# A change to a kernel

A Trainium2 kernel in Tile. Each change is traced through the code before it is run; then its result is given, and at the end why.

## The inputs

From the reference program:

~~~python
D_MODEL = 1024
BATCH = 1
SEQ = 256
DEPTH = 2
HEAD_DIM = 64
N_MOBA_HEADS = 8
N_FOX_HEADS = 8
N_ATTN_HEADS = N_MOBA_HEADS + N_FOX_HEADS
ATTN_WIDTH = N_ATTN_HEADS * HEAD_DIM
ROPE_DIMS = HEAD_DIM // 4
ROPE_THETA = 500000.0
MOBA_BLOCK = 256
MOBA_TOPK = 3
MOBA_QCHUNK = 64
FOX_QBLOCK = 128
FOX_BIAS_MEAN = 2.0
D_RNN = 1280
N_RNN_BLOCKS = 10
RNN_BLOCK_W = D_RNN // N_RNN_BLOCKS
CONV_WIDTH = 4
RG_C = 8.0
D_FF = 2816
N_EXPERTS = 8
TOP_K = 2
D_EXPERT = 3584
MOE_BLOCK = 256
N_EVEN_LAYERS = (DEPTH + 1) // 2
N_ODD_LAYERS = DEPTH // 2
NORM_EPS = 1e-6
kernel_name = "hybrid_moba_fox_rglru_moe"
~~~

The reference program's inputs, by name, type and shape:

~~~text
x: float32 [1, 256, 1024]
c: float32 [1, 1024]
w_ada: float32 [2, 1024, 6144]
b_ada: float32 [2, 6144]
norm_g: float32 [2, 4, 1024]
attn_w_in: float32 [1, 1024, 3080]
fox_b_f: float32 [1, 8]
attn_w_out: float32 [1, 1024, 1024]
ffn_w_gate: float32 [1, 1024, 2816]
ffn_w_up: float32 [1, 1024, 2816]
ffn_w_down: float32 [1, 2816, 1024]
lru_w_in: float32 [1, 1024, 2560]
lru_conv_w: float32 [1, 4, 1280]
lru_conv_b: float32 [1, 1280]
lru_w_a: float32 [1, 10, 128, 128]
lru_b_a: float32 [1, 1280]
lru_w_x: float32 [1, 10, 128, 128]
lru_b_x: float32 [1, 1280]
lru_lambda: float32 [1, 1280]
lru_w_out: float32 [1, 1280, 1024]
moe_w_router: float32 [1, 1024, 8]
moe_b_router: float32 [1, 8]
moe_w_gate: float32 [1, 8, 1024, 3584]
moe_w_up: float32 [1, 8, 1024, 3584]
moe_w_down: float32 [1, 8, 3584, 1024]
~~~

## The kernel

This version passes the check below. Parts that the changes do not touch are left out, as marked.

~~~python
from contextlib import ExitStack
import concourse.bass as bass
import concourse.tile as tile
from concourse.bass import ds
from concourse import mybir
from concourse._compat import with_exitstack
F32 = mybir.dt.float32
F32R = mybir.dt.float32r
BF16 = mybir.dt.bfloat16
U32 = mybir.dt.uint32
I32 = mybir.dt.int32
AF = mybir.ActivationFunctionType
# ... lines 13 to 15 left out
P = 128
D = 1024
S = 256
KT = 8
# ... lines 20 to 24 left out
SUB = 1024
# ... lines 26 to 28 left out
WARM = (14, 4, 2)
SM_SPEC = [
    ("ada_b", 96), ("norm_g", 64), ("conv_w", 40), ("conv_b", 10), ("rb_a", 10), ("rb_x", 10),
    ("lam", 10), ("router", 64), ("router_b", 8), ("wf", 64), ("bf", 1),
    ("ident", 128), ("mask", 256), ("utri", 128), ("iota", 128),
# ... lines 34 to 42 left out
def phases(chunks):
    out, prev = [], None
    for u, c in chunks:
        out += [(u, c, 0), (u, c, 1)]
        if prev:
            out.append((*prev, 2))
# ... lines 49 to 55 left out
        spots = [(*chunks[k], 1), (*chunks[k], 2), (*chunks[k + 1], 2)]
        for w in range(3):
            out.insert(out.index(spots[w]) + 1, (1, c, w))
    return out
MOE_PHASES = moe_phases()
C_PHASES = MOE_PHASES[[ph[0] > 3 for ph in MOE_PHASES].index(True):]
def dense_plan():
    def ada(layer, s):
        return [("ada", layer, s, j) for j in range(KT)]
    def mix(main, fill):
        out, nf = [], len(fill) // 2
        nm = len(main) // 2
        done = 0
        for i in range(nm):
            out += main[2 * i:2 * i + 2]
            want = min(nf, -(-(i + 1) * nf * 6 // (nm * 5)))
            while done < want:
                out += fill[2 * done:2 * done + 2]
                done += 1
        return out + fill[2 * done:]
    plan = []
    for i in range(4):
        plan += [("ada", 0, w, 2 * i + j) for w in (1, 0) for j in range(2)]
        plan += [("v", h, i) for h in range(2)]
# ... lines 80 to 86 stand in the diff
    for c in range(6):
        n = 4 if c < 5 else 2
        ffn += [("fg", 4 * c + j) for j in range(n)]
        ffn += [("fu", 4 * c + j) for j in range(n)]
        ffn += [("fd", 4 * c + j) for j in range(n)]
    plan += mix(ffn, ada(1, 1) + ada(1, 0) + ada(1, 2) + ada(1, 4) + ada(1, 3))
    lru = []
    for n in range(10):
        if n in (2, 6):
            lru.append(("ax", n // 4))
        lru.append(("lu", n))
    lru += [("ax", 2)] + [("lg", n) for n in range(10)] + [("lo", n) for n in range(10)]
    a5 = ada(1, 5)
    plan += lru[:20] + a5[:2] + lru[20:24] + a5[2:4] + lru[24:28]
    plan += a5[4:6] + lru[28:30] + a5[6:] + lru[30:] + [("pad",)]
    assert len(plan) % 2 == 0
    return plan
@with_exitstack
def trunk_kernel(ctx, tc, xin, cbc, sm_d, at_d, wd, wm, out, stage=9):
    nc = tc.nc
    ctx.enter_context(tc.manual_schedule())
    V, A, T, G, SY = nc.vector, nc.scalar, nc.tensor, nc.gpsimd, nc.sync
    const = ctx.enter_context(tc.tile_pool(name="const", bufs=1))
    raws = ctx.enter_context(tc.tile_pool(name="raws", bufs=N_RAW))
# ... lines 111 to 113 left out
    def bank(tag, bufs=1, dt=F32, shape=(P, 512)):
        return ps.tile(list(shape), dt, name=tag, tag=tag, bufs=bufs)
    def wbank():
        return bank("B", 4)
    x = const.tile([P, 2, D], F32, name="x")
    sm = const.tile([P, SM_COLS], F32, name="sm")
    pd = ExitStack()
    poolD = pd.enter_context(tc.tile_pool(name="poolD", bufs=1))
    cond = poolD.tile([P, D], F32, name="cond")
    modc = const.tile([P, 96], F32, name="modc")
    mhalf = const.tile([P, 2], F32, name="mhalf")
    G.memset(mhalf, -0.5)
    def C(name):
        o, w = SM[name]
        return sm[:, o:o + w]
    ident = C("ident")
    class Stream:
        def __init__(s, pages, kinds):
# ... lines 132 to 134 left out
            s.raw = {}
# ... lines 136 to 138 left out
            s.free, s.used, s.split = list(range(N_SPLIT)), [], 0
        def load(s):
            while s.dma_at < len(s.pages):
                if s.live < N_RAW:
                    make = None
                    tiles = [raws.tile([P, 2 * SUB], F32, name="raw")]
                    s.live += 1
                elif s.spare:
                    make = s.spare.pop(0)
# ... lines 148 to 150 left out
                src = s.pages[s.dma_at]()
                src = src if len(src.shape) == 2 else src.rearrange("a p c -> p (a c)")
# ... lines 153 to 157 left out
                for i, t in enumerate(tiles):
                    SY.dma_start(t, src[:, i * w:(i + 1) * w])
                s.raw[s.dma_at - 1] = make, subs
        def step(s):
# ... lines 162 to 164 left out
            src = s.raw[page][1][s.at % 2]
            s.at += 1
            whole = kind[-1] == "raw"
            kept = page if s.at % 2 == 0 and kind[-1] in ("raw", "both") else None
            if s.at % 2 == 0 and kept is None:
                s.over(page)
            if whole:
                s.used.append((None, kept))
                s.ready.append((None, None, kind, src))
            elif kind[0] == "ada":
                _, layer, which, j = kind
                col = layer * 48 + which * 8 + j
                V.tensor_tensor_reduce(src, src, cond, 1.0, 0.0, op0=ALU.mult, op1=ALU.add,
                                       accum_out=modc[:, col:col + 1])
            elif kind[0] != "pad":
                i = s.free.pop(0)
                s.used.append((i, kept))
                s.split += 1
                hi, lo = s.pair(i, F32R, ("whi", "wlo"))
                n = 2 if s.at == len(s.kinds) else 1
                for i in range(0, SUB, SUB // n):
                    q = slice(i, i + SUB // n)
                    split(hi[:, q], lo[:, q], src[:, q], s.act)
                s.ready.append((hi, lo, kind, src))
        def over(s, page):
            make = s.raw[page][0]
            if make is None:
                s.live -= 1
            elif 2 * page + 2 < make[1]:
                s.spare.append(make)
            elif len(make) > 2:
                make[3].append(make[2])
        def pair(s, i, dt=F32, names=("raw", "raw")):
            return [hl.tile([P, SUB], dt, name=n, tag=f"{t}{i}") for n, t in zip(names, ("whi", "wlo"))]
        def lend_pair(s, last, then=None):
            i = s.free.pop()
            s.spare.append((lambda: s.pair(i), last, i, s.free if then is None else then))
        def release(s, n):
            for i, page in s.used[:n]:
                if i is not None:
                    s.free.append(i)
                    s.split -= 1
# ... lines 207 to 209 left out
        def fill(s, cap=None, ada=2):
            cap = s.cap if cap is None else cap
            s.load()
            while s.at < len(s.kinds):
# ... lines 214 to 216 left out
                if s.kinds[s.at][-1] == "raw":
# ... lines 218 to 222 left out
                elif s.split >= cap or not s.free:
# ... lines 224 to 226 left out
        def next(s, want=None):
            while not s.ready:
                s.step()
            w = s.ready.pop(0)
            assert want is None or w[2][0] == want, (w[2], want)
            return w
# ... lines 233 to 247 left out
    if stage >= 4:
        for u, c, w in MOE_PHASES:
            for h in range(2):
                i = c * 6 + w * 2 + h
                pages.append((lambda i=i: wm[0:1, i]) if u == 0 else ranked(u - 1, i))
                kinds += [("gud"[w], "raw" if u > 3 else "both" if u == 1 else "split")] * 2
    ws = Stream(pages, kinds)
    def mods(layer, which):
        o = layer * 48 + which * 8
        return modc[:, o:o + 8], C("ada_b")[:, o:o + 8]
    def norm_g(layer, i):
        o = (layer * 4 + i) * 8
        return C("norm_g")[:, o:o + 8]
    def pre_mod(layer, sc, sh, gi, ab=None, c=slice(0, 8)):
        a, b = ab or [const.tile([P, 8], F32, name=n, bufs=1) for n in ("modA", "modB")]
        m, bias = mods(layer, sc)
        V.scalar_tensor_tensor(a[:, c], m[:, c], 1.0, bias[:, c], op0=ALU.add, op1=ALU.add)
        V.tensor_tensor(a[:, c], a[:, c], norm_g(layer, gi)[:, c], op=ALU.mult)
        m, bias = mods(layer, sh)
        V.tensor_tensor(b[:, c], m[:, c], bias[:, c], op=ALU.add)
# ... lines 268 to 270 left out
    def gate_cols(layer, which, gi):
        g = gcol["g"] = tmp.tile([P, 8], F32, name="gcol", bufs=1)
        m, bias = mods(layer, which)
        V.tensor_tensor(g, m, bias, op=ALU.add)
        V.tensor_tensor(g, g, norm_g(layer, gi), op=ALU.mult)
    def gate_steps(pool, tag):
        g = gcol["g"]
        grow = rows["g"] = pool.tile([P, D], F32, name="grow", tag=tag, bufs=1)
        for h in range(2):
            b = wbank()
            for k in range(4):
                T.matmul(b[:, k * P:(k + 1) * P], g[:, h * 4 + k:h * 4 + k + 1].to_broadcast([P, P]),
                         ident, start=True, stop=True)
                yield
            A.activation(grow[:, h * 512:(h + 1) * 512], b, AF.Copy)
    def gate_rows():
        for _ in gate_steps(const, "grow"):
            pass
    def rstd(parts):
        v = tmp.tile([P, 1], F32, name="var", bufs=4)
        V.scalar_tensor_tensor(v, parts[:, 0:1], EPS, parts[:, 1:2], op0=ALU.add, op1=ALU.add)
        r = tmp.tile([P, 1], F32, name="rstd", bufs=4)
        G.tensor_tensor(r, v, mhalf[:, 0:1], op=ALU.pow)
        return r
    def sumsq(src_halves):
        parts = tmp.tile([P, 2], F32, name="parts", bufs=4)
        for h in range(2):
            sq = tmp.tile([P, 512], BF16, name="sq", bufs=1)
            A.activation(sq, src_halves[h], AF.Square, scale=1.0 / 32, accum_out=parts[:, h:h + 1])
        return parts
    def new_xs():
        return const.tile([P, 2, D], F32, name="xs", tag="xs", bufs=1)
    def pre_norm(tt, xs):
        r = rstd(sumsq([x[:, tt, :512], x[:, tt, 512:]]))
        for h in range(2):
            c = slice(h * 512, (h + 1) * 512)
            V.tensor_scalar(xs[:, tt, c], x[:, tt, c], r, None, op0=ALU.mult)
        return r
    def post_norm(tt, y):
        r = rstd(sumsq(y))
        yg = tmp.tile([P, D], F32, name="yg", bufs=1)
# ... lines 312 to 314 left out
        for h in range(2):
            c = slice(h * 512, (h + 1) * 512)
            V.scalar_tensor_tensor(x[:, tt, c], yg[:, c], r, x[:, tt, c], op0=ALU.mult, op1=ALU.add)
    def transposes(xs, tt, banks):
        for k in range(KT):
            T.transpose(banks[k // 2][:, (k % 2) * 256 + tt * P:(k % 2) * 256 + (tt + 1) * P],
                        xs[:, tt, k * P:(k + 1) * P], ident)
    def split(hi, lo, v32, act=False):
        if act:
            A.activation(hi, v32, AF.Copy)
        else:
            V.tensor_copy(hi, v32)
        V.tensor_tensor(lo, v32, hi.bitcast(F32), op=ALU.subtract)
    def new_hT():
        return [const.tile([P, KT, S], F32R, name=n, tag=n, bufs=1) for n in ("hThi", "hTlo")]
    def make_hT(banks, a, b, pool, hT, ks=range(KT), act=False):
        for k in ks:
            v32 = pool.tile([P, S], F32, name="v32", bufs=2)
            A.activation(v32, banks[k // 2][:, (k % 2) * 256:(k % 2) * 256 + 256], AF.Identity,
                         scale=a[:, k:k + 1], bias=b[:, k:k + 1])
            split(hT[0][:, k], hT[1][:, k], v32, act)
        return hT
    def mm3(o, lh, ll, rh, rl, start, stop):
        T.matmul(o, lh, rh, start=start, stop=False)
        T.matmul(o, lh, rl, start=False, stop=False)
        T.matmul(o, ll, rh, start=False, stop=stop)
    def wstat(o, w, hi, lo):
        wh, wl = w[:2]
        for k in range(KT):
            c = slice(k * P, (k + 1) * P)
            mm3(o, wh[:, c], wl[:, c], hi[:, k], lo[:, k], k == 0, k == KT - 1)
    def y_banks():
        return [[bank("y0"), bank("y1")], [bank("t", 2), bank("t", 2)]]
    def down(Y, tt, yh, yl, w, start, stop):
        for h in range(2):
            c = slice(h * 512, (h + 1) * 512)
            mm3(Y[tt][h], yh, yl, w[0][:, c], w[1][:, c], start, stop)
    def warm(b, w, n):
        for _ in range(n):
            T.matmul(b, w[:, :P], w[:, :512], start=True, stop=True)
    def finish(Y, last, nxt):
        for tt in range(2):
            for h in range(2):
                c = slice(h * 512, (h + 1) * 512)
                for i, (w, yh, yl, st) in enumerate(last):
                    mm3(Y[tt][h], yh(tt), yl(tt), w[0][:, c], w[1][:, c], st, i == len(last) - 1)
        for tt in range(2):
            post_norm(tt, Y[tt])
        if not nxt:
# ... lines 364 to 370 stand in the diff
        return banks, rs
    def store():
        SY.dma_start(out.rearrange("(t p) d -> p t d", p=P), x)
# ... lines 374 to 387 stand in the diff
    cosT, sinT, rot = at[:, 0:256], at[:, 256:512], at[:, 512:640]
    SY.dma_start(x, xin.rearrange("(t p) d -> p t d", p=P))
    SY.dma_start(cond, cbc)
    SY.dma_start(sm, sm_d)
    ws.load()
    A.activation(cond, cond, AF.Silu)
    xs = new_xs()
    banks = [wbank() for _ in range(4)]
    for tt in range(2):
        pre_norm(tt, xs)
        transposes(xs, tt, banks)
    ab, hT = None, new_hT()
    hi, lo = hT
    vb = [[bank("y0"), bank("y1")], [bank("t", 2), bank("t", 2)]]
    for i in range(4):
        for _ in range(4):
            ws.step()
        kk = range(2 * i, 2 * i + 2)
        ab = pre_mod(0, 1, 0, 0, ab, slice(2 * i, 2 * i + 2))
        ws.step()
        make_hT(banks, *ab, poolH, hT, kk, True)
        ws.step()
        for h in range(2):
            w = ws.next("v")
            for k in kk:
                c = slice((k % 2) * 512, (k % 2) * 512 + 512)
                for tt in range(2):
                    t = slice(tt * P, tt * P + P)
                    mm3(vb[h][tt], hi[:, k, t], lo[:, k, t], w[0][:, c], w[1][:, c], k == 0, k == 7)
        ws.release(2)
        if i == 2:
            ws.load()
            SY.dma_start(at, at_d)
    ws.fill(2)
# ... lines 422 to 435 stand in the diff
        T.matmul(rb[:, :S], rot, q32, start=True, stop=True)
# ... lines 437 to 457 stand in the diff
        A.activation(e1, e1, AF.Exp, scale=-1.0)
        A.activation(za, za, AF.Exp, scale=-1.0)
        V.tensor_scalar(e2, e1, 1.0, None, op0=ALU.add)
        A.activation(za, za, AF.Ln, bias=1.0)
        A.activation(s8, e2, AF.Ln)
        yield
        V.scalar_tensor_tensor(z, z, 0.0, za, op0=ALU.min, op1=ALU.subtract)
# ... lines 465 to 473 stand in the diff
        V.tensor_tensor(s8, s8, e3, op=ALU.mult)
        V.tensor_tensor(e1, e1, msk, op=ALU.mult)
        V.tensor_tensor(s8, s8, e1, op=ALU.add)
        yield
        V.tensor_scalar(e2, lam, -1.0, 0.0, op0=ALU.mult, op1=ALU.max)
        V.tensor_tensor(s8, s8, e2, op=ALU.add)
# ... lines 480 to 488 stand in the diff
    pend, fox = None, forget()
    for i in range(16):
        w = ws.next()
        kind, j = w[2]
        b = wbank()
        wstat(b[:, :S], w, hi, lo)
        if j < 4:
# ... lines 496 to 502 stand in the diff
        if pend:
            rope(*pend)
        pend = (kind, j) if j < 4 else None
    pb.close()
# ... lines 507 to 542 stand in the diff
        sums = poolB.tile([P, 4], F32, name="sums", bufs=2)
        for hh in range(2):
            for tt in range(2):
                c = slice(0, P) if tt == 0 else slice(P, 384)
                j = hh * 2 + tt
# ... lines 548 to 589 stand in the diff
    probs, outs = {}, {}
    for p in range(10):
        if p == 3:
            gate_cols(0, 2, 1)
        if p == 5:
            gate_rows()
        if p == 7:
            ws.cap = 3
# ... lines 598 to 623 stand in the diff
        return
    pb.close()
    pa.close()
    pa = ExitStack()
    poolH = pa.enter_context(tc.tile_pool(name="poolF", bufs=1))
    hi, lo = make_hT(banks, ma, mb, poolH, new_hT())
    ws.cap = DENSE_AHEAD
    ws.done(1, ada=1)
    Y = y_banks()
    for c in range(6):
        n = 4 if c < 5 else 2
        bs = [wbank() for _ in range(n)]
        acts = []
        for j in range(n):
            w = ws.next("fg")
            wstat(bs[j][:, :S], w, hi, lo)
            ws.done(ada=1 if c < 2 else 2)
        for j in range(n):
            w = ws.next("fu")
            wstat(bs[j][:, S:], w, hi, lo)
            sg = poolH.tile([P, S], F32, name="sg", bufs=2)
            A.activation(sg, bs[j][:, :S], AF.Silu)
            a32 = poolH.tile([P, S], F32, name="a32", bufs=2)
            V.tensor_tensor(a32, sg, bs[j][:, S:], op=ALU.mult)
            ah = poolH.tile([P, S], F32R, name="ah", bufs=5)
            al = poolH.tile([P, S], F32R, name="al", bufs=5)
            split(ah, al, a32, True)
            acts.append((ah, al))
# ... lines 652 to 658 left out
        if c < 5:
            for j in range(n):
                w = ws.next("fd")
                for tt in range(2):
                    down(Y, tt, part(acts[j][0])(tt), part(acts[j][1])(tt), w, c == 0 and j == 0, False)
                ws.done(ada=1 if c < 2 else 2)
        else:
            last = []
            for j in range(n):
                last.append((ws.next("fd"), part(acts[j][0]), part(acts[j][1]), False))
            ma, mb = pre_mod(1, 1, 0, 0)
            banks, _ = finish(Y, last, stage > 2)
    if stage == 2:
# ... lines 672 to 675 left out
    def lend(make, last):
        ws.spare.append((make, len(plan) + 2 * last))
    def spare(tag, w=2 * SUB, pool=None, bufs=1):
        return (pool or poolM).tile([P, w], F32, name="raw", tag=tag, bufs=bufs)
    pa = ExitStack()
    poolR = pa.enter_context(tc.tile_pool(name="poolR", bufs=1))
# ... lines 682 to 684 left out
    hi, lo = make_hT(banks, ma, mb, poolR, new_hT())
    ws.done(len(last))
    ge = poolR.tile([P, N_RNN, S], F32, name="ge")
    cw, cb_ = C("conv_w"), C("conv_b")
    axw = []
    def conv_step(n, b):
        u = b[:, :S]
        cv = conv[:, n]
        A.activation(cv, u, AF.Identity, scale=cw[:, 30 + n:31 + n], bias=cb_[:, n:n + 1])
        for j in (2, 1, 0):
            sft = 3 - j
            V.scalar_tensor_tensor(cv[:, sft:], u[:, :S - sft], cw[:, j * 10 + n:j * 10 + n + 1], cv[:, sft:],
                                   op0=ALU.mult, op1=ALU.add)
    chl = {}
    def conv_split(n):
        ch = poolR.tile([P, S], F32R, name="ch", bufs=2)
        cl = poolR.tile([P, S], F32R, name="cl", bufs=2)
        split(ch, cl, conv[:, n], True)
        chl[n] = ch, cl
    def gates_mm(n):
        w = axw[n // 4]
        b = wbank()
        ch, cl = chl.pop(n)
        for g in range(2):
            c = slice((n % 4) * 256 + g * P, (n % 4) * 256 + g * P + P)
            mm3(b[:, g * S:(g + 1) * S], w[0][:, c], w[1][:, c], ch, cl, True, True)
        return b
    def gates_act(n, b):
        A.activation(rg[n // 5][:, n % 5], b[:, :S], AF.Sigmoid, bias=C("rb_a")[:, n:n + 1])
        ig = poolR.tile([P, S], F32, name="ig", bufs=2)
        A.activation(ig, b[:, S:], AF.Sigmoid, bias=C("rb_x")[:, n:n + 1])
# ... lines 716 to 719 left out
    def recur(g):
        r, a_, c = rg[g], aa[g], conv[:, 5 * g:5 * g + 5]
        A.activation(r, r, AF.Sqrt)
        V.scalar_tensor_tensor(r, a_, 1.0, r, op0=ALU.add, op1=ALU.mult)
        V.tensor_tensor(r, r, c, op=ALU.mult)
        V.memset(a_[:, :, 0:1], 0.0)
        V.tensor_tensor_scan(*[t.rearrange("p n s -> p (n s)") for t in (c, a_, r)], 0.0,
                             op0=ALU.mult, op1=ALU.add)
    def gated(a, z):
# ... lines 729 to 732 left out
        split(*[t[:, a - 5 * g:z - 5 * g] for t in ys[g]], conv[:, a:z], True)
    def exp_tanh(f, dst, scale, g):
        for i in range(5):
            n = 5 * g + i
            A.activation(dst[g][:, i], rg[g][:, i], f, scale=scale[:, n:n + 1])
    def gelu(n):
        A.activation(ge[:, n:n + 2], gbk.pop(n).rearrange("p (a b) -> p a b", a=2), AF.Gelu_apprx_tanh)
# ... lines 740 to 750 left out
    for n in range(2 * N_RNN):
        ws.cap = 5 if n < N_RNN else DENSE_AHEAD
        if n in (2, 6, N_RNN):
            axw.append(ws.next("ax"))
        if n < N_RNN:
            w = ws.next("lu")
            b = wbank()
            wstat(b[:, :S], w, hi, lo)
        else:
            m = n - N_RNN
            w = ws.next("lg")
            if m % 2 == 0:
                b = gbk[m] = wbank()
            wstat(b[:, (m % 2) * S:(m % 2 + 1) * S], w, hi, lo)
# ... lines 765 to 779 left out
    ws.act = True
    if stage > 3:
        lend(lambda: [spare("hThi", pool=const)], 90)
        lend(lambda: [spare("hTlo", pool=const)], 90)
        for _ in range(2):
            ws.lend_pair(len(plan) + 2 * 30)
    gated(8, 10)
    Y = y_banks()
    last = []
    for n in range(N_RNN):
        ws.cap = 5
        w = ws.next("lo")
# ... lines 792 to 794 left out
        if n < 8:
            for tt in range(2):
                down(Y, tt, part(yh)(tt), part(yl)(tt), w, n == 0, False)
# ... lines 798 to 800 left out
        else:
            last.append((w, part(yh), part(yl), False))
# ... lines 803 to 805 left out
    def router(tt, banks):
        t = slice(tt * P, (tt + 1) * P)
        if not tt:
            rsb["h"] = poolR.tile([P, KT, S], F32, name="h32", tag="ge")
        for k in range(KT):
            o = rsb["h"][:, k, t]
            src = banks[k // 2][:, (k % 2) * 256 + tt * P:(k % 2) * 256 + (tt + 1) * P]
            if (k > 5, k % 2)[tt]:
                V.tensor_scalar(o, src, ma[:, k:k + 1], mb[:, k:k + 1], op0=ALU.mult, op1=ALU.add)
# ... lines 815 to 819 left out
    banks, rx = finish(Y, last, stage > 3)
    if stage > 3:
        for tt in range(2):
# ... lines 823 to 831 left out
    poolM = pa.enter_context(tc.tile_pool(name="poolM", bufs=1))
# ... lines 833 to 844 left out
    for tt in range(2):
# ... lines 846 to 849 left out
    for tt in range(2):
# ... lines 851 to 859 left out
    one = poolM.tile([P, 1], BF16, name="one")
# ... lines 861 to 865 left out
    for tt in range(2):
        V.max(m8[:, tt], lg[:, tt])
    for tt in range(2):
# ... lines 869 to 873 left out
    V.tensor_tensor(sel, oh0, wt, op=ALU.add)
# ... lines 875 to 888 left out
    def extra():
        if not rest:
            rest.append(poolM.tile([P, SUB], F32, name="extra", tag="half"))
        return rest[0]
    def gather(items, cols, units, new_bank=lambda: bank("t", 2), taken={}):
# ... lines 894 to 903 left out
        res, spans = [], []
# ... lines 905 to 926 left out
        for k in range(KT):
# ... lines 928 to 938 left out
            for o, n, x2 in spans:
                for q in range(2):
                    j = k - 1 + q
                    A.activation(v[:, q, o:o + n] if x2 else xr[:, j], b[:, q * 256 + o:q * 256 + o + n], AF.Identity,
                                 scale=ma[:, j:j + 1], bias=mb[:, j:j + 1])
# ... lines 944 to 960 left out
    class Unit:
        def __init__(s, rank, weight, kind, base=0):
# ... lines 963 to 967 left out
        def maps(s):
            for i in range(s.tiles):
                m = poolM.tile([P, 2, S], F32, name="map", tag="v32", bufs=1)[:, :, :P]
                for tt in range(2):
                    o, src = m[:, tt], iota
                    if s.packs[i]:
                        o = o.rearrange("p (a b) -> p a b", a=2)
                        src = iota[:, :64].unsqueeze(1).to_broadcast([P, 2, 64])
# ... lines 976 to 1022 left out
        def turn(s, a):
            res = []
            for t in range(s.tiles):
                if t:
                    yield None
                b = bank("t", 2)
                for j in range(4):
                    T.transpose(b[:, j * P:(j + 1) * P], a[t][:, j * P:(j + 1) * P], ident)
                if s.packs[t]:
                    v = poolM.tile([P, 2, S], F32, name="v32", bufs=1)[:, 0]
                    A.activation(v, b[:, :256], AF.Silu)
                    hc = packed_hT()
                    V.tensor_tensor(hc, v, b[:, 256:], op=ALU.mult)
                    res.append(hc)
                else:
                    hh = poolM.tile([P, 512], F32R, name="hTh", bufs=2)
                    hlo = poolM.tile([P, 512], F32R, name="hTl", bufs=2)
                    A.activation(hh, b, AF.Copy)
                    V.tensor_tensor(hlo, b, hh.bitcast(F32), op=ALU.subtract)
                    res.append((hh, hlo))
            yield res
        def down(s, ws_, hT, c, beside, end):
            def piece(yb, w, t, j, first, last):
                if s.packs[t]:
                    m = (0, 2, 1, 3)[j]
                    halves(yb[0], hT[t][:, m * 64:m * 64 + 64], w[3], 512, first, last)
                    return
                for h in range(2):
                    q = slice(h * 512, h * 512 + 512)
                    hh, hlo = hT[t]
                    sl = slice(j * P, (j + 1) * P)
                    mm3(yb[h], hh[:, sl], hlo[:, sl], w[0][:, q], w[1][:, q], first, last)
            if not s.wide:
                if c == 0:
                    s.yb = [bank("y0")] if s.packed else [bank("y0"), bank("y1")]
                for j in range(4):
                    w = ws_.next("d")
                    piece(s.yb, w, 0, j, c == 0 and j == 0, c == N_CH - 1 and j == 3)
                    if j == 3:
                        end()
                    beside(j)
                    ws_.done()
                return
            if c == 0:
                s.ya = [poolM.tile([P, D], F32, name="ya", tag="xhi"), extra()[:, 512:]]
            ww = [ws_.next("d") for _ in range(4)]
            for t in (1, 0):
                yb = [bank("y1")] if t else [wbank(), wbank()]
                for j in range(4):
                    piece(yb, ww[j], t, j, j == 0, j == 3)
                    if not t and j < 3:
                        beside(j)
                        ws_.done()
                for h, b in enumerate(yb):
                    o = s.ya[t][:, h * 512:h * 512 + 512]
                    if c == 0:
                        V.tensor_copy(o, b)
                    else:
                        V.tensor_tensor(o, o, b, op=ALU.add)
            end()
            beside(3)
            ws_.done()
    class Moe:
# ... lines 1086 to 1122 left out
        def turn(s, t):
            t[2] = True
            h = next(t[3])
            if h:
                s.hT[t[0], t[1]] = h
                s.turns.remove(t)
# ... lines 1129 to 1132 left out
        def down(s, u, c, hT, beside):
            if c == 0 and not u.wide:
                s.drain(s.late)
            def end():
                if c == N_CH - 1:
                    if len(u.pt) < u.tiles:
                        s.drain(s.tasks)
                    s.drain(s.late)
                    s.late.append(s.scatter(u))
                    s.tick()
            u.down(s.ws, hT, c, beside, end)
# ... lines 1144 to 1177 left out
        def finish(s, close):
            s.drain(s.tasks)
            for ready in s.late.pop(0):
                if ready:
                    next(close)
            s.drain([close])
# ... lines 1184 to 1188 left out
    for _ in prep:
# ... lines 1190 to 1199 left out
    pr = poolM.tile([P, 2, 7], F32, name="pr")
    wtr = poolM.tile([P, 2, 7], F32, name="wtr")
    jk = poolM.tile([P, 8], F32, name="jk")
    def ranks():
# ... lines 1204 to 1208 left out
        for tt in range(2):
# ... lines 1210 to 1223 left out
        V.tensor_reduce(over, srt, axis=AX.X, op=ALU.max)
        V.tensor_scalar(over, over, 0.0, None, op0=ALU.max)
        V.tensor_copy(overi, over)
        yield
        V.tensor_tensor(ohr, iota8.unsqueeze(1).to_broadcast([P, 7, 8]),
                        permf[:, 0:7].unsqueeze(2).to_broadcast([P, 7, 8]), op=ALU.is_equal)
        prod = poolM.tile([P, 512], F32, name="sg", bufs=2)[:, :112]
        prod = prod.rearrange("p (t r e) -> p t r e", t=2, r=7)
        for src, dst in ((p1, pr), (wt, wtr)):
            V.tensor_tensor(prod, src.unsqueeze(2).to_broadcast([P, 2, 7, 8]),
                            ohr.unsqueeze(1).to_broadcast([P, 2, 7, 8]), op=ALU.mult)
            V.tensor_reduce(dst, prod, axis=AX.X, op=ALU.add)
# ... lines 1236 to 1238 left out
    units = [unit0] + [Unit(column(pr, r), column(wtr, r), "ABBCCCC"[r]) for r in range(7)]
    def quad():
        return [(column(pr, r), 64, 0) for r in range(3, 7)]
# ... lines 1242 to 1246 left out
    pair = [(column(pr, r), P, 0) for r in (1, 2)]
    both = [(column(pr, 0), n, b) for n, b in ((P, 0), (64, P), (64, P + 64))]
# ... lines 1249 to 1259 left out
    def preload():
        for tt in range(2):
            for h, q in enumerate(cols):
                if tt and h:
                    yield
                b = units[7].sums[tt][h] = wbank()
                T.matmul(b, ident, total["acc"][:, tt, q], start=True, stop=False)
                yield
    cols = [slice(0, 512), slice(512, 1024)]
    units[7].sums = [[None] * 2 for _ in range(2)]
    plan[7, 6, 1] = [preload()]
    for ph in MOE_PHASES:
        if ph == (7, 3, 0):
            gate_cols(1, 5, 3)
            moe.tasks.append(gate_steps(const, "hThi"))
            flag = nc.values_load(overi[0:1, 0:1], min_val=0, max_val=S)
        if ph == (4, 0, 0):
            ws.free.append(place.pop())
            lent = 0
            lend(lambda: [spare("hThi", pool=const)], 300)
        if ph[0] > 3 and lent < 4 and ws.free:
            ws.lend_pair(len(pages) * 2)
            lent += 1
        moe.tasks += plan.get(ph, [])
        ws.cap = 4 if ph in C_PHASES else N_SPLIT
        moe.phase(units[ph[0]], *ph[1:], ph == MOE_PHASES[-2])
    res = const.tile([P, 2, D], F32, name="res", tag="hTlo")
    def closing(y):
        rs = []
        for tt in range(2):
            parts = sumsq(y[tt])
            for h, q in enumerate(cols):
                V.tensor_tensor(res[:, tt, q], y[tt][h], rows["g"][:, q], op=ALU.mult)
            rs.append(rstd(parts))
            yield
        for tt in range(2):
            for q in cols:
                V.scalar_tensor_tensor(res[:, tt, q], res[:, tt, q], rs[tt], x[:, tt, q], op0=ALU.mult, op1=ALU.add)
                SY.dma_start(out[tt * P:(tt + 1) * P, q], res[:, tt, q])
    acc = total["acc"]
    moe.finish(closing(units[7].sums))
    for tt in range(2):
        for h, q in enumerate(cols):
            A.activation(acc[:, tt, q], units[7].sums[tt][h], AF.Copy)
    with tc.If(flag > 0):
# ... lines 1305 to 1307 left out
        V.tensor_scalar(capv, iota8, 0.0, float(P), op0=ALU.is_equal, op1=ALU.mult)
        for r in range(7):
            V.tensor_scalar(tt8, ohr[:, r], float(CAPS[r]), None, op0=ALU.mult)
            V.tensor_tensor(capv, capv, tt8, op=ALU.add)
        for tt in range(2):
            V.tensor_tensor(p1[:, tt], p1[:, tt], capv, op=ALU.subtract)
# ... lines 1314 to 1317 left out
        xsp[:] = [poolM.tile([P, 2, D], F32R, name=n, tag=n) for n in ("xhi", "xlo")]
        for tt in range(2):
            r = rstd(sumsq([x[:, tt, :512], x[:, tt, 512:]]))
            for h in range(2):
                q = slice(h * 512, (h + 1) * 512)
                z = poolM.tile([P, 512], F32, name="sg", bufs=2)
                V.tensor_scalar(z, x[:, tt, q], r, None, op0=ALU.mult)
                split(xsp[0][:, tt, q], xsp[1][:, tt, q], z, True)
        with tc.For_i(0, N_EXP) as e:
            V.tensor_scalar(tt8, iota8, ctr, None, op0=ALU.is_equal)
            V.tensor_scalar(ctr, ctr, 1.0, None, op0=ALU.add)
            for tt in range(2):
                for q, src in ((0, p1), (1, wt)):
                    V.tensor_tensor_reduce(jk, src[:, tt], tt8, 1.0, 0.0, op0=ALU.mult, op1=ALU.add,
                                           accum_out=ro[:, tt, q:q + 1])
            un = Unit(column(ro, 0), column(ro, 1), "B")
            for _ in gather([(un.rank, P, 0), (column(zero, 0), P, 0)], [0], [un]):
                pass
            for _ in un.maps():
# ... lines 1337 to 1339 left out
            for u, c, w in order:
                for h in range(2):
                    pg.append(lambda c=c, w=w, h=h: wm[ds(e, 1), c * 6 + w * 2 + h])
                    kd += [("gud"[w], "split")] * 2
            m = Moe(Stream(pg, kd), False)
            for ph in order:
                m.phase(un, *ph[1:])
# ... lines 1347 to 1349 left out
def dense_pieces(i):
    import numpy as np
    ada = i["w_ada"]
    win, wo = i["attn_w_in"][0], i["attn_w_out"][0]
    fg, fu, fd = i["ffn_w_gate"][0], i["ffn_w_up"][0], i["ffn_w_down"][0]
    lin, lout = i["lru_w_in"][0], i["lru_w_out"][0]
    ax = np.zeros((12, 2, P, P), lin.dtype)
    ax[:10, 0] = i["lru_w_a"][0]
    ax[:10, 1] = i["lru_w_x"][0]
    ax = ax.reshape(3, 8, P, P).transpose(0, 2, 1, 3).reshape(3, P, SUB)
    def ks(w, j):
        return w[:, j * P:(j + 1) * P].reshape(KT, P, P).transpose(1, 0, 2).reshape(P, SUB)
    def rows(w, j):
        return w[j * P:(j + 1) * P]
    def piece(kind):
        k = kind[0]
        if k == "ada":
            _, layer, s, j = kind
            c = s * D + j * P
            return ada[layer][:, c:c + P].T
        if k == "v":
            _, h, q = kind
            w = win[q * 256:(q + 1) * 256, 2048 + h * 512:2048 + (h + 1) * 512]
            return w.reshape(2, P, 512).transpose(1, 0, 2).reshape(P, SUB)
# ... lines 1374 to 1377 left out
        if k == "wo":
            return rows(wo, kind[1])
# ... lines 1380 to 1389 left out
        if k == "lo":
# ... lines 1391 to 1393 left out
        return np.zeros((P, SUB), lin.dtype)
    plan = dense_plan()
    out = np.empty((len(plan) // 2, P, 2, SUB), lin.dtype)
    for n, kind in enumerate(plan):
        out[n // 2, :, n % 2] = piece(kind)
    return out.reshape(len(plan) // 2, P, 2 * SUB)
def layout(i):
    import numpy as np
    f = np.float32
    def cols(a):
        a = np.asarray(a)
        return a.reshape(-1, P).T
    sm = np.zeros((P, SM_COLS), f)
    def put(name, v):
        o, w = SM[name]
        sm[:v.shape[0], o:o + w] = v
    put("ada_b", cols(i["b_ada"]))
    put("norm_g", cols(i["norm_g"]))
    put("conv_w", cols(i["lru_conv_w"]))
    put("conv_b", cols(i["lru_conv_b"]))
    put("rb_a", cols(i["lru_b_a"]))
    put("rb_x", cols(i["lru_b_x"]))
    put("lam", cols(i["lru_lambda"]))
# ... lines 1417 to 1423 stand in the diff
    put("mask", np.concatenate([np.zeros((P, P), f), tri], axis=1))
    put("utri", (ar[:, None] < ar[None, :]).astype(f))
    put("iota", np.broadcast_to(ar.astype(f) + 1, (P, P)))
    put("caps", np.broadcast_to(np.array(CAPS + [P], f), (P, 8)))
    put("fold", np.concatenate([np.eye(64, dtype=f)] * 2))
    put("iota8", np.broadcast_to(np.arange(8, dtype=f), (P, 8)))
    at = np.zeros((P, 640), f)
    half = 8
    inv = np.power(f(500000.0), -np.arange(half, dtype=f) / f(half)).astype(f)
    ang = (np.arange(S, dtype=f)[:, None] * inv[None, :]).astype(f)
    cos, sin = np.cos(ang.astype(np.float64)).astype(f), np.sin(ang.astype(np.float64)).astype(f)
    at[:, 0:256] = 1.0
    for hh in range(2):
        for d in range(half):
            for o, sg in ((0, -1.0), (half, 1.0)):
                r = hh * 64 + o + d
                at[r, 0:256] = cos[:, d]
                at[r, 256:512] = sin[:, d]
                src = hh * 64 + (half - o) + d
                at[src, 512 + r] = sg
    mg = i["moe_w_gate"][0].reshape(8, 4, 2, P, N_CH, 512)
    mu = i["moe_w_up"][0].reshape(8, 4, 2, P, N_CH, 512)
    md = i["moe_w_down"][0].reshape(8, N_CH, 2, 2, P, D)
    wm = np.empty((8, N_CH, 3, 2, P, 2, SUB), f)
    for n, w in enumerate((mg, mu)):
        t = w.transpose(0, 4, 1, 3, 2, 5).reshape(8, N_CH, 2, 2, P, SUB)
        wm[:, :, n] = t.transpose(0, 1, 2, 4, 3, 5)
    wm[:, :, 2] = md.transpose(0, 1, 2, 4, 3, 5)
    wm = wm.reshape(8, N_CH * 6, P, 2 * SUB)
    return {
        "x": np.ascontiguousarray(i["x"][0]),
        "c": np.ascontiguousarray(np.broadcast_to(i["c"].reshape(1, D), (P, D))),
# ... lines 1456 to 1458 left out
def kernel(**inputs):
    import numpy as np
    import concourse.bacc as bacc
    from concourse.bass_utils import run_bass_kernel_spmd
    laid = layout({k: np.asarray(v) for k, v in inputs.items()})
    nc = bacc.Bacc("TRN2", target_bir_lowering=False, num_devices=1)
    arrays, args = {}, []
    for name in _INS:
        a = laid[name]
        arrays[f"in_{name}_dram"] = a
        args.append(nc.dram_tensor(f"in_{name}_dram", a.shape, mybir.dt.from_np(a.dtype),
                                   kind="ExternalInput").ap())
    args.append(nc.dram_tensor("out_0_dram", (S, D), F32, kind="ExternalOutput").ap())
# ... lines 1472 to 1474 left out
    return r.results[0]["out_0_dram"].reshape(1, S, D)
~~~

## The check

Each version is built for the chip and then run in the instruction-level simulator with its race detector on. The run must end, and the outputs must be finite and agree with the reference within bounds. A version can fail by a data race, a semaphore race, a deadlock, NaN or inf, wrong values, a read of memory that it has not written, or a refusal by the build. The simulator fills memory that was never written with NaN and refuses most reads of bytes that still belong to an earlier tile. Tile gives a tile its slot at its first write; tiles of one tag take their slots in the order in which the code first writes them, while other ready work may be reordered; a deadlock over slots is found when the kernel is built. The race detector takes semaphore waits and drains, with what follows from them, as order. Queue order serves between TensorE's matmuls and transposes, except in the row-tile case below; on another engine it does not order a compute instruction's write after an earlier compute instruction's read, whatever the distance. It also counts as data races, when nothing orders them, two engines on one PSUM bank and 32-partition quadrant, reads included; two matmuls from different row tiles of one tiling mode into one bank and quadrant; and two Pool instructions in which different Q7 cores both read or both write the same 16 partitions, the cores being counted from each operand's start partition. A wait on an engine's compute instruction covers its earlier compute instructions. Most reads of SBUF or PSUM bytes last written under another tensor's name are refused, padding included.

## Change 1, to the kernel above

~~~diff
--- before.py
+++ after.py
@@ -80,7 +80,7 @@
     att = []
     for h in range(8):
         att += [("q", h), ("k", h)]
-    att += [("wo", p) for p in range(8)]
+    att += [("wo", p, "raw") for p in range(8)]
     late = ada(0, 2) + ada(0, 4) + ada(0, 3) + ada(0, 5)
     plan += att[:8] + mix(att[8:16], late[:8]) + mix(att[16:], late[8:])
     ffn = []
@@ -364,7 +364,7 @@
             return None, None
         rs = []
         xs, banks = new_xs(), [wbank() for _ in range(4)]
-        warm(banks[3], last[-1][0][0], WARM[0])
+        warm(banks[3], last[-1][0][0] if last else hi[:, 0:4].rearrange("p k s -> p (k s)"), WARM[0])
         for tt in range(2):
             rs.append(pre_norm(tt, xs))
             transposes(xs, tt, banks)
@@ -374,14 +374,12 @@
     pa = ExitStack()
     poolA = pa.enter_context(tc.tile_pool(name="poolA", bufs=1))
     qk, qk32 = {}, {}
-    for j in range(2, 8):
+    for j in range(8):
         for kind in "qk":
-            qk[kind, j] = [poolA.tile([P, S], F32R, name=f"{kind}{n}{j}") for n in ("hi", "lo")]
-    vhi = poolA.tile([P, 2, D], F32R, name="vhi")
-    vlo = poolA.tile([P, 2, D], F32R, name="vlo")
-    id8 = poolA.tile([8, 8], F32R, name="id8")
-    c8h = poolA.tile([8, S], F32R, name="c8h")
-    c8l = poolA.tile([8, S], F32R, name="c8l")
+            qk[kind, j] = poolA.tile([P, S], F32, name=f"{kind}{j}")
+    v32 = poolA.tile([P, 2, D], F32, name="vall")
+    idsel = poolA.tile([P, 8], F32, name="idsel")
+    c8 = poolA.tile([P, S], F32, name="c8")
     pb = ExitStack()
     poolH = pb.enter_context(tc.tile_pool(name="poolH", bufs=1))
     at = poolH.tile([P, 640], F32, name="at")
@@ -422,14 +420,19 @@
     for h in range(2):
         c = slice(h * 512, h * 512 + 512)
         for tt in range(2):
-            A.activation(vhi[:, tt, c], vb[h][tt], AF.Copy)
-        for tt in range(2):
-            V.tensor_tensor(vlo[:, tt, c], vb[h][tt], vhi[:, tt, c].bitcast(F32), op=ALU.subtract)
+            if h:
+                V.tensor_copy(v32[:, tt, c], vb[h][tt])
+            else:
+                A.activation(v32[:, tt, c], vb[h][tt], AF.Copy)
     ws.fill()
-    wf_hi = poolH.tile([P, 64], F32R, name="wf_hi")
-    wf_lo = poolH.tile([P, 64], F32R, name="wf_lo")
-    split(wf_hi, wf_lo, C("wf"))
-    V.tensor_copy(id8, ident[:8, :8])
+    wf_hi = poolH.tile([P, KT, 72], F32R, name="wf_hi")
+    wf_lo = poolH.tile([P, KT, 72], F32R, name="wf_lo")
+    for t in (wf_hi, wf_lo):
+        V.memset(t[:, :, 8:64].bitcast(F32), 0.0)
+    for o in (0, 64):
+        split(wf_hi[:, :, o:o + 8], wf_lo[:, :, o:o + 8], C("wf").rearrange("p (k e) -> p k e", k=KT))
+    V.tensor_tensor(idsel, ident[:, 0:8], ident[:, 64:72], op=ALU.add)
+    G.memset(c8, 0.0)
     def rope(kind, j):
         q32 = qk32.pop((kind, j))
         rb = wbank()
@@ -437,21 +440,19 @@
         t2 = poolH.tile([P, S], F32, name="rt2", bufs=2)
         V.tensor_tensor(t2, rb[:, :S], sinT, op=ALU.mult)
         G.tensor_tensor(q32, q32, cosT, op=ALU.mult)
-        V.tensor_tensor(q32, t2, q32, op=ALU.add)
-        split(*qk[kind, j], q32, True)
+        V.tensor_tensor(qk[kind, j], t2, q32, op=ALU.add)
     s8 = const.tile([P, N_RNN], F32, name="s8")
     s4 = const.tile([P, N_RNN], F32, name="s4")
     def forget():
         fb = wbank()
         for k in range(KT):
-            c = slice(k * 8, k * 8 + 8)
-            mm3(fb[:8, :S], wf_hi[:, c], wf_lo[:, c], hi[:, k], lo[:, k], k == 0, k == 7)
-        z, za, ones8 = [poolH.tile([8, S], F32, name=n) for n in ("fz", "fza", "ones8")]
+            mm3(fb[:72, :S], wf_hi[:, k], wf_lo[:, k], hi[:, k], lo[:, k], k == 0, k == 7)
+        z, za, ones8 = [poolH.tile([72, S], F32, name=n) for n in ("fz", "fza", "ones8")]
         e1, e2, e3, msk = [poolH.tile([P, N_RNN], F32, name=n) for n in ("e1", "e2", "e3", "msk")]
         lam = C("lam")
         V.memset(ones8, 1.0)
         V.scalar_tensor_tensor(e1, lam, -1.0, lam, op0=ALU.mult, op1=ALU.max)
-        A.activation(z, fb[:8, :S], AF.Identity, bias=C("bf")[:8])
+        A.activation(z, fb[:72, :S], AF.Identity, bias=C("bf")[:72])
         yield
         V.scalar_tensor_tensor(za, z, -1.0, z, op0=ALU.mult, op1=ALU.max)
         yield
@@ -465,9 +466,8 @@
         V.tensor_scalar(e2, e2, -1.0, None, op0=ALU.add)
         V.tensor_scalar(z, z, -8.0, None, op0=ALU.mult)
         V.tensor_scalar(msk, e2, 0.0, None, op0=ALU.is_equal)
-        V.tensor_tensor_scan(za, ones8, z, 0.0, op0=ALU.mult, op1=ALU.add)
+        V.tensor_tensor_scan(c8[:72], ones8, z, 0.0, op0=ALU.mult, op1=ALU.add)
         V.tensor_tensor(e3, e2, msk, op=ALU.add)
-        split(c8h, c8l, za)
         yield
         V.reciprocal(e3, e3)
         V.tensor_tensor(s8, s8, e1, op=ALU.mult)
@@ -480,9 +480,6 @@
         V.tensor_scalar(s4, s8, 4.0, None, op0=ALU.mult)
         V.tensor_scalar(s8, s8, -8.0, None, op0=ALU.mult)
         yield
-    qk01 = const.tile([P, 8, S], F32R, name="qk01", tag="xs", bufs=1)
-    for n in range(4):
-        qk["qk"[n % 2], n // 2] = qk01[:, 2 * n], qk01[:, 2 * n + 1]
     ADA_QK = [0, 0, 1, 1, 1, 0, 1, 1, 1, 2, 2, 1, 1, 1, 1, 1]
     ADA_SCORE = [2, 0, 1, 1, 2, 2, 3, 1, 3, 1]
     ADA_OUT = [0, 2, 1, 1, 1, 2, 0, 2, 0, 1]
@@ -496,7 +493,7 @@
             qk32[kind, j] = poolH.tile([P, S], F32, name="qk32", tag="v32", bufs=2)
             A.activation(qk32[kind, j], b[:, :S], AF.Copy)
         else:
-            split(*qk[kind, j], b[:, :S], True)
+            A.activation(qk[kind, j], b[:, :S], AF.Copy)
         if i > 8:
             next(fox, None)
         ws.done(ada=ADA_QK[i])
@@ -507,36 +504,27 @@
     pb = ExitStack()
     poolB = pb.enter_context(tc.tile_pool(name="poolB", bufs=1))
     mask = C("mask")
-    pts = []
-    pt4 = const.tile([P, 4, 512], F32R, name="pt4", tag="hThi", bufs=1)
+    pt4 = const.tile([P, 4, 384], F32, name="pt4", tag="hThi", bufs=1)
     pr4 = const.tile([P, 4, 384], F32, name="pr4", tag="hTlo", bufs=1)
-    for i in range(2):
-        ph, pl = pt4[:, 2 * i], pt4[:, 2 * i + 1]
-        V.memset(ph[:, 384:512].bitcast(F32), 0.0)
-        V.memset(pl[:, 384:512].bitcast(F32), 0.0)
-        pts.append((ph, pl))
     def scores(p):
-        (qh, ql), (kh, kl) = qk["q", p], qk["k", p]
+        q, k = qk["q", p], qk["k", p]
         mx = poolB.tile([P, 4], F32, name="mx", bufs=2)
-        res = []
-        for hh in range(2):
-            r = slice(hh * 64, hh * 64 + 64)
-            sb = wbank()
-            for tt in range(2):
-                t = slice(tt * P, tt * P + P)
-                o = sb[:, tt * S:(tt + 1) * S]
+        res = [pr4[:, 2 * (p % 2) + hh] for hh in range(2)]
+        sb = [wbank() for _ in range(2)]
+        for tt in range(2):
+            n = P + tt * P
+            for hh in range(2):
+                r = slice(hh * 64, hh * 64 + 64)
+                o = sb[hh][:, tt * S:tt * S + n]
                 if p >= 4:
                     head = (p - 4) * 2 + hh
-                    one = id8[:, head:head + 1].to_broadcast([8, P])
-                    T.matmul(o, one, c8h, start=True, stop=False)
-                    T.matmul(o, one, c8l, start=False, stop=False)
-                mm3(o, qh[r, t], ql[r, t], kh[r], kl[r], p < 4, True)
-            pr = pr4[:, 2 * (p % 2) + hh]
-            V.tensor_tensor_reduce(pr[:, :P], sb[:, :P], mask[:, P:], 1.0, -3.0e38, op0=ALU.add,
+                    T.matmul(o, idsel[r, head:head + 1].to_broadcast([64, P]), c8[r, :n], start=True, stop=False)
+                T.matmul(o, q[r, tt * P:tt * P + P], k[r, :n], start=p < 4, stop=True)
+        for hh, (b, pr) in enumerate(zip(sb, res)):
+            V.tensor_tensor_reduce(pr[:, :P], b[:, :P], mask[:, P:], 1.0, -3.0e38, op0=ALU.add,
                                    op1=ALU.max, accum_out=mx[:, hh * 2:hh * 2 + 1])
-            V.tensor_tensor_reduce(pr[:, P:], sb[:, S:], mask, 1.0, -3.0e38, op0=ALU.add, op1=ALU.max,
+            V.tensor_tensor_reduce(pr[:, P:], b[:, S:], mask, 1.0, -3.0e38, op0=ALU.add, op1=ALU.max,
                                    accum_out=mx[:, hh * 2 + 1:hh * 2 + 2])
-            res.append(pr)
         V.tensor_scalar(mx, mx, -0.125, None, op0=ALU.mult)
         return res, mx
     def exps(res, mx):
@@ -548,42 +536,34 @@
                 A.activation(res[hh][:, c], res[hh][:, c], AF.Exp, scale=0.125, bias=mx[:, j:j + 1],
                              accum_out=sums[:, j:j + 1])
         return sums
-    def norms(res, sums):
-        for hh in range(2):
-            for tt in range(2):
-                c = slice(0, P) if tt == 0 else slice(P, 384)
-                r = sums[:, hh * 2 + tt:hh * 2 + tt + 1]
-                A.activation(res[hh][:, c], res[hh][:, c], AF.Copy, scale=r)
-    def turn(p, res):
+    def norms(sums):
+        dg = poolB.tile([P, 4, P], F32, name="dg", bufs=2)
+        for j in range(4):
+            G.tensor_scalar(dg[:, j], ident, sums[:, j:j + 1], None, op0=ALU.mult)
+        return dg
+    def turn(p, res, dg):
         for hh in range(2):
             pr = res[hh]
             b = wbank()
-            T.transpose(b[:, 0:P], pr[:, P:2 * P], ident)
-            T.transpose(b[:, P:2 * P], pr[:, 0:P], ident)
-            T.transpose(b[:, 2 * P:3 * P], pr[:, 2 * P:3 * P], ident)
-            ph, pl = pts[hh]
-            A.activation(ph[:, :384], b[:, :384], AF.Copy)
-            V.tensor_tensor(pl[:, :384], b[:, :384], ph[:, :384].bitcast(F32), op=ALU.subtract)
+            T.matmul(b[:, 0:P], pr[:, P:2 * P], dg[:, 2 * hh + 1], start=True, stop=True)
+            T.matmul(b[:, P:2 * P], pr[:, 0:P], dg[:, 2 * hh], start=True, stop=True)
+            T.matmul(b[:, 2 * P:3 * P], pr[:, 2 * P:3 * P], dg[:, 2 * hh + 1], start=True, stop=True)
+            A.activation(pt4[:, 2 * (p % 2) + hh], b[:, :384], AF.Copy)
     def heads_out(p):
         b = wbank()
-        c = slice(p * P, p * P + P)
-        for hh in range(2):
-            ph, pl = pts[hh]
-            for kt in range(2):
-                t = slice(kt * 256, kt * 256 + 256)
-                mm3(b[:, hh * 256:hh * 256 + 256], vhi[:, kt, c], vlo[:, kt, c], ph[:, t], pl[:, t],
-                    kt == 0, kt == 1)
-        oh = poolB.tile([P, S], F32R, name="oh", bufs=2)
-        ol = poolB.tile([P, S], F32R, name="ol", bufs=2)
-        for hh in range(2):
-            r = slice(hh * 64, hh * 64 + 64)
-            src = b[r, hh * 256:hh * 256 + 256]
-            A.activation(oh[r], src, AF.Copy)
-        for hh in range(2):
-            r = slice(hh * 64, hh * 64 + 64)
-            src = b[r, hh * 256:hh * 256 + 256]
-            V.tensor_tensor(ol[r], src, oh[r].bitcast(F32), op=ALU.subtract)
-        return oh, ol
+        for kt in range(2):
+            n = 256 - kt * P
+            for hh in range(2):
+                c = p * P + hh * 64
+                T.matmul(b[hh * 64:hh * 64 + 64, :n], v32[:, kt, c:c + 64],
+                         pt4[:, 2 * (p % 2) + hh, kt * 256:kt * 256 + n], start=kt == 0, stop=kt == 1)
+        o = poolB.tile([P, S], F32, name="o", bufs=3)
+        V.tensor_copy(o, b[:, :S])
+        return o
+    def out_proj(p, o, w, end):
+        for tt in range(2):
+            for h in range(2):
+                T.matmul(Y[tt][h], o_of(o)(tt), w[3][:, h * 512:h * 512 + 512], start=p == 0, stop=end)
     Y = y_banks()
     def o_of(t):
         return lambda tt: t[:, (1 - tt) * P:(2 - tt) * P]
@@ -598,26 +578,21 @@
         if p < 8:
             res, mx = scores(p)
         if 0 <= p - 1 < 8:
-            turn(p - 1, probs.pop(p - 1))
+            turn(p - 1, *probs.pop(p - 1))
         if p < 8:
             sums = exps(res, mx)
             ws.fill(0, ADA_SCORE[p])
             V.reciprocal(sums, sums)
         if 0 <= p - 2 < 7:
-            w = ws.next("wo")
-            oh, ol = outs.pop(p - 2)
-            for tt in range(2):
-                down(Y, tt, o_of(oh)(tt), o_of(ol)(tt), w, p == 2, False)
+            out_proj(p - 2, outs.pop(p - 2), ws.next("wo"), False)
         if 0 <= p - 1 < 8:
             outs[p - 1] = heads_out(p - 1)
         if p < 8:
-            norms(res, sums)
-            probs[p] = res
+            probs[p] = res, norms(sums)
         ws.done(int(0 <= p - 2 < 7), ada=ADA_OUT[p])
-    w = ws.next("wo")
-    oh, ol = outs.pop(7)
+    out_proj(7, outs.pop(7), ws.next("wo"), True)
     ma, mb = pre_mod(0, 4, 3, 2)
-    banks, _ = finish(Y, [(w, o_of(oh), o_of(ol), False)], stage > 1)
+    banks, _ = finish(Y, [], stage > 1)
     if stage == 1:
         store()
         pb.close(); pa.close(); pd.close()
@@ -1417,7 +1392,9 @@
     put("router", i["moe_w_router"][0].reshape(KT, P, 8).transpose(1, 0, 2).reshape(P, 64))
     put("router_b", np.broadcast_to(i["moe_b_router"].reshape(1, 8), (P, 8)))
     put("wf", i["attn_w_in"][0][:, 3072:].reshape(KT, P, 8).transpose(1, 0, 2).reshape(P, 64))
-    put("bf", i["fox_b_f"].reshape(8, 1))
+    bf = np.zeros((72, 1), f)
+    bf[:8] = bf[64:] = i["fox_b_f"].reshape(8, 1)
+    put("bf", bf)
     ar = np.arange(P)
     put("ident", np.eye(P, dtype=f))
     tri = np.where(ar[None, :] <= ar[:, None], 0.0, NEG).astype(f)
~~~

### Trace

**Step 1. The hunks in order.**
- `dense_plan`: the eight `wo` pieces get a third field, `"raw"`.
- `finish`: the operand of `warm` becomes `last[-1][0][0] if last else hi[:, 0:4].rearrange(...)`.
- Pools: `qk` becomes one F32 `[P, S]` tile per (kind, j); `v32`, `idsel` and `c8` replace `vhi/vlo`, `id8`, `c8h/c8l`.
- After the V product: two half copies into `v32`, `wf_hi/wf_lo` of `[P, KT, 72]`, `idsel` summed, `c8` cleared by Pool.
- `rope` and `forget`: direct F32 writes; 72 rows instead of 8; the scan writes `c8[:72]`.
- `qk01`, which used tag `xs`, goes away.
- Attention: `pt4` becomes F32 `[P, 4, 384]` under tag `hThi`; its memsets go. `scores`, `turn`, `heads_out` and a new `out_proj` are rewritten with plain F32 matmuls, and `norms` builds `dg` on Pool.
- Loop and tail: `out_proj(7, ..., True)`, then `finish(Y, [], stage > 1)`.
- `layout`: `bf` becomes 72 rows.

**Step 2. Raw `wo` pieces.** In `step`, `whole = kind[-1] == "raw"` holds, so `s.ready.append((None, None, kind, src))` puts the raw F32 page half at index 3. `out_proj` reads `w[3][:, h * 512:h * 512 + 512]`, which fits the 1024 columns of a half. `piece` reads only `kind[1]` for `wo`. The page is kept through `s.used.append((None, kept))`, and `release` tests `if i is not None` before returning a split pair. The raw branch of `fill` is left out. Within the printed lines this closes.

**Step 3. Forget gate on 72 rows.** Does each column of `wf_hi` have a writer? Columns 8:64 come from the memset, and 0:8 and 64:72 from the two `split` calls, so all 72 are written. `fb[:72]` has M = 72 and fits one bank. Rows 8 to 63 give z = 0 with bias 0 from `bf = np.zeros((72, 1), f)`, hence finite values. `put` stores 72 rows of an array that starts at zero. `c8` rows 72 to 127 come from `G.memset(c8, 0.0)`. For row tile 64, `idsel[64 + e, e]` is 1 through `ident[:, 64:72]`, and `c8[64 + e]` holds head e. All other rows meet a zero times a finite value. Closed.

**Step 4. Score matmuls and row tiles.** Trip p = 0: hh = 0 reads partitions 0:64 and writes `sb[0]`; hh = 1 reads 64:128 and writes `sb[1]`. Could two row tiles meet in one bank? `sb = [wbank() for _ in range(2)]` gives each hh its own live tile, and both matmuls at p >= 4 use the same `r`. The Trainium skill's PSUM page names different row tiles in one bank as the collision; here each bank sees one row tile. For tt = 0 only 128 columns are written (0:128), and only `b[:, :P]` is read; for tt = 1, 256:512 is written and `b[:, S:]` read. No unwritten column is read. With p = 4, the first matmul has `start=True` and the second `start=False`. The tt = 1 start clears the bank's bits, but tt = 0 has already finished its group. Closed.

**Step 5. `turn` and `heads_out`.** `pr.T @ dg` scales each query column by its reciprocal sum: `dg[:, 2*hh+1]` serves tt = 1, matching j = hh*2 + tt. `pt4` columns are then tt = 1 keys 0:128, tt = 0 keys 0:128, tt = 1 keys 128:256. In `heads_out`, kt = 0 takes 256 columns and kt = 1 takes 256:384 onto columns 0:128, the causal case. Outputs at partitions 0:64 and 64:128 are different quadrants of one bank and share the full 128-row span, so the `start` of hh = 1 leaves hh = 0 alone. Columns 128:256 are written only by the kt = 0 matmuls, with `stop=False`; the PSUM page says `last_mm` has no observable effect on hardware. `o_of` picks `(1 - tt) * P`, which agrees.

Pool's `dg` reads `ident` and `sums` in SBUF, all from partition 0, and writes SBUF; this is legal for the engine.

**Step 6. The new operand of `warm`.** Which tile is `hi` when `finish(Y, [], stage > 1)` runs? It was bound at `ab, hT = None, new_hT()` and `hi, lo = hT`. `new_hT` makes it with `const.tile([P, KT, S], F32R, name=n, tag=n, bufs=1)`, so tag `hThi`, one slot. The next binding in the printed code is `hi, lo = make_hT(banks, ma, mb, poolH, new_hT())`, which follows this `finish`. `finish` assigns no `hi` of its own, so it reads the first tile.

Between them stands `pt4 = const.tile([P, 4, 384], F32, name="pt4", tag="hThi", bufs=1)`: same pool, same tag, one slot. Its first write is `A.activation(pt4[:, 2 * (p % 2) + hh], b[:, :384], AF.Copy)` in `turn(0)`, at p = 1.

**Step 7. Following the slot.** A tile's release depends on all of its accessors. The first `hi` now has a last accessor in `warm(banks[3], ...)`: 14 matmuls at the end of attention, with `last` empty. `pt4` must have that slot at p = 1, so its first write waits for the release of `hi`. The release waits for `warm`.

Can `warm` go ahead of `pt4`? It sits on TensorE behind `heads_out(0)` to `heads_out(7)` in written order, and those read `pt4`. It also writes `banks[3]`, a `B` bank whose turn comes after the banks of all the earlier attention steps; the `B` banks of `turn` are released only by the `pt4` copies. The chain is `pt4` write, `hi` release, `warm`, earlier attention matmuls, `pt4` write: a cycle on every schedule. The passing code had a weight pair here, because `last` held the `wo` item.

**Step 8. Could it appear as something else?** Were the slot taken from `hi` regardless, the 14 matmuls would read `pt4`'s bytes under the name of `hi`, which would be a stale read. Since the release counts every accessor, the cycle is met first, during the build.

**Step 9. Other places.** `finish` with an empty `last` adds no matmuls, and Y is closed by `end=True`. `xs` is made again by `new_xs()` after `qk01` is gone; its old readers are the first transposes, so its slot frees. `pr4` under `hTlo` has no late reader of `lo`. Nothing further is found.

**Step 10. Weighing.** The attention arithmetic holds. The certain fault is the late read of the first `hi` after its single slot has been promised to `pt4`. The forecast is a slot deadlock found at the build; a stale read is the alternative form.

Verdict before the run: it deadlocks (chance of passing: 4 in 100).

### Result

The version deadlocked.

~~~text
DeadlockException: Deadlock detected!
Tile pt4_1041 (needed by I-1090, InstActivation from kernel.py::551) is waiting for a slot of tag 'hThi' of pool 'const' (bufs=1); all of that tag's slots are held by hThi_164.
Tile raw_1116 (needed by I-1117, InstDMACopy from kernel.py::159) is waiting for a slot of tag 'raw' (without tag= or offset=, a tile's tag is its name) of pool 'raws' (bufs=5); all of that tag's slots are held by raw_1035, raw_1066, raw_719, raw_908, raw_975.
If the tiles on a line above must be live at the same time, raise bufs= for their tag or give some of them another tag.
  line 1449, in kernel: with tile.TileContext(nc) as tc:
~~~

## Trying a fix

Steps 6 and 7 found this: `pt4_1041`, wanted by I-1090 (line 551, the copy in `turn`), waits on `hThi_164`, the first `hi`, kept by `warm`. The `raw` line likely follows from blocked readers. The repair needs a live operand; `v32` has its own slot.

~~~diff
--- before.py
+++ after.py
@@ -365,5 +365,5 @@
         rs = []
         xs, banks = new_xs(), [wbank() for _ in range(4)]
-        warm(banks[3], last[-1][0][0] if last else hi[:, 0:4].rearrange("p k s -> p (k s)"), WARM[0])
+        warm(banks[3], last[-1][0][0] if last else v32[:, 0], WARM[0])
         for tt in range(2):
             rs.append(pre_norm(tt, xs))
~~~

`v32[:, 0]` offers 1024 finite, written columns in `poolA`, which closes only after `finish`. The first `hi` is then free after the forget gate and last `k` product, so `pt4` gets its slot. The warm products become plain F32, and the transposes overwrite them. The remaining risk is a fault the build had not reached: the bookkeeping of kept `wo` pages in left-out lines, or a bound in the rewritten attention. Chance of passing: 82 in 100.

The patched version passed the check.

The run confirms that the late read of the first `hi` was the fault: with `v32[:, 0]` as operand the build ends and the check passes, though the patched version was not run on a chip. The patch cures the fault and adds no wait that attention depends on. It gives up the F32R operand of this one `warm`; the fourteen matmuls stay. That the `raw` line follows from blocked readers rests partly on left-out lines.

## Why change 1 failed

With `bufs=1`, a slot passes to the next tile of its tag when every accessor of the earlier tile is done, so a late reader must not depend on work that needs the later tile's first write. The rule on release is Tile's; the wait comes from the message. Before the change `last` held the `wo` item, so `warm` read the high tile of a split weight pair, and the last readers of `hi` stood before the loop that writes `pt4`.

On a chip. The build stops while the instructions are being ordered, so no program exists and nothing reaches a chip.

The trace in hindsight. Step 7 decided it, and the result and the passing repair bear it out. The wait on `raws` was not foreseen; it went away with the same one-line patch and was no second fault.

Step 1 is false in a detail: "two half copies into `v32`"; `for h in range(2)` with `for tt in range(2)` makes four copies, two per engine. The conclusion does not use it.

Step 2 rested on the left-out raw branch of `fill`. The patched version keeps the raw `wo` pieces and the score, `turn` and `heads_out` lines, so the conclusions of steps 2 to 5 stand under the check. Step 8's stale read did not occur; it was only an alternative.

To carry over. When a change adds a late read of an old tile, list the later tiles of its pool and tag, and check that the new reader does not depend on work that needs the first write of a tile that must wait for its slot; with `bufs=1` that is already the next tile of the tag.
